# A change to a kernel

A Trainium2 kernel in Tile. Each change is traced through the code before it is run; then its result is given, and at the end why.

## The inputs

From the reference program:

~~~python
D_MODEL = 1024
BATCH = 1
SEQ = 1024
DEPTH = 2
GRID_W = 64
CTX_LEN = 256
N_MOD = 6
EPS = 1e-6
MLA_HEADS = 8
MLA_NOPE = 64
MLA_ROPE = 32
MLA_V = 64
MLA_Q_LORA = 256
MLA_KV_LORA = 128
ROPE_BASE = 10000.0
Q_BLOCK = 128
CONV_CH = 256
CONV_K = 31
HY_CH = 256
HY_ORDER = 2
HY_SHORT_K = 3
HY_EMB = 33
HY_BANDS = 16
HY_HID = 64
HY_DECAY_SLOW = 3.07
HY_DECAY_FAST = 15.35
MLA_OUT = MLA_HEADS * MLA_V
MIX_WIDTH = MLA_OUT + CONV_CH + HY_CH
OFF_KV = MLA_Q_LORA
OFF_CONV = OFF_KV + MLA_KV_LORA + MLA_ROPE
OFF_HY = OFF_CONV + 2 * CONV_CH
IN_COLS = OFF_HY + (HY_ORDER + 1) * HY_CH
N_EXPERTS = 16
EXPERT_FF = 1024
CAPACITY_FACTOR = 2
kernel_name = 'hybrid_mla_conformer_hyena_ec_block'
~~~

The reference program's inputs, by name, type and shape:

~~~text
x: float32 [1, 1024, 1024]
c: float32 [1, 1024]
ctx: float32 [1, 256, 1024]
c_ctx: float32 [1024]
mod_w: float32 [2, 1024, 6144]
mod_b: float32 [2, 6144]
norm1_g: float32 [2, 1024]
w_in: float32 [2, 1024, 1696]
q_a_g: float32 [2, 256]
w_q_b: float32 [2, 256, 768]
kv_a_g: float32 [2, 128]
w_kv_b: float32 [2, 128, 1024]
conv_dw_w: float32 [2, 31, 256]
conv_dw_b: float32 [2, 256]
conv_ln_g: float32 [2, 256]
conv_ln_b: float32 [2, 256]
hy_short_w: float32 [2, 3, 768]
hy_short_b: float32 [2, 768]
hy_w1: float32 [2, 33, 64]
hy_b1: float32 [2, 64]
hy_w2: float32 [2, 64, 64]
hy_b2: float32 [2, 64]
hy_w3: float32 [2, 64, 1024]
hy_sin_freq: float32 [2, 2, 64]
hy_decay: float32 [2, 256]
hy_skip: float32 [2, 2, 256]
group_norm_g: float32 [2, 1024]
w_out: float32 [2, 1024, 1024]
norm2_g: float32 [2, 1024]
router_w: float32 [2, 1024, 16]
w_gate: float32 [2, 16, 1024, 1024]
w_up: float32 [2, 16, 1024, 1024]
w_down: float32 [2, 16, 1024, 1024]
final_norm_g: float32 [1024]
~~~

## The kernel

This version passes the check below. Parts that the changes do not touch are left out, as marked.

~~~python
import math
from contextlib import ExitStack
from types import SimpleNamespace
import numpy as np
import concourse.bass as bass
import concourse.tile as tile
from concourse import bacc as _bacc
from concourse import mybir
from concourse.bass_utils import run_bass_kernel_spmd as _run
from concourse.masks import make_identity
F32 = mybir.dt.float32
F32R = mybir.dt.float32r
U32 = mybir.dt.uint32
AF = mybir.ActivationFunctionType
ALU = mybir.AluOpType
AX = mybir.AxisListType
# ... lines 17 to 22 stand in the diff
def _bc(ap, n):
    return bass.AP(tensor=ap.tensor, offset=ap.offset, ap=[[0, n]] + [list(x) for x in ap.ap])
def lap(parts):
    before = iter(())
    for part in parts:
        for late in part:
            yield
            if next(before, None):
                yield
            if late:
                break
        for _ in before:
            yield
        before = part
    for _ in before:
        yield
class Kernel:
    def __init__(self, nc, tc, A, out, es, dbg=None):
        self.nc, self.tc, self.A, self.out, self.dbg = nc, tc, A, out, dbg or {}
        self.T, self.S, self.V, self.G = nc.tensor, nc.scalar, nc.vector, nc.gpsimd
        self.pp = None
        self.dp = es.enter_context(tc.tile_pool(name="dram", bufs=1, space=bass.MemoryType.DRAM))
        self.cp = es.enter_context(tc.tile_pool(name="const", bufs=1))
        self.n = 0
    def pool(self, es, name, bufs=2):
        return es.enter_context(self.tc.tile_pool(name=name, bufs=bufs, reuse_waits="tile"))
    def banks(self, es, **tags):
        assert sum(tags.values()) <= 8
        self.n += 1
        pool = es.enter_context(self.tc.tile_pool(name=f"psum{self.n}", bufs=1, space=bass.MemoryType.PSUM, reuse_waits="tile"))
        def ps(tag, shape=(128, 512)):
            self.n += 1
            return pool.tile(list(shape), F32, name=f"{tag}{self.n}", tag=tag, bufs=tags[tag])
        return ps
    def t(self, pool, shape, dt, tag, bufs=None):
        self.n += 1
        return pool.tile(list(shape), dt, name=f"{tag}_{self.n}", tag=tag, bufs=bufs)
# ... lines 60 to 62 left out
    def hilo(self, hi, lo, src, eng=None):
        self.S.activation(hi, src, AF.Copy)
        (eng or self.V).tensor_tensor(lo, src, hi.bitcast(F32), ALU.subtract)
    def mm3(self, out, ah, al, bh, bl, first, last):
        mm = self.T.matmul
        mm(out, ah, bh, start=first, stop=False, skip_group_check=True)
        mm(out, ah, bl, start=False, stop=False, skip_group_check=True)
        mm(out, al, bh, start=False, stop=last, skip_group_check=True)
    def mm(self, out, a, b, first=True, last=True):
        self.T.matmul(out, a, b, start=first, stop=last, skip_group_check=True)
    def rsqrt(self, out, ss):
        n = out.shape[-1]
        self.G.tensor_scalar(out, ss, EPS, None, ALU.add)
        self.G.tensor_tensor(out, out, self.mhalf[: out.shape[0], :n], ALU.pow)
    def consts(self):
        nc, A, cp = self.nc, self.A, self.cp
# ... lines 79 to 82 left out
        self.ones = self.t(cp, [128, 64], F32, "ones")
        self.V.memset(self.ones, 1.0)
# ... lines 85 to 94 left out
        self.modd = [self.t(d, [6, 2, 1024], F32, f"modd{l}") for l in range(2)]
# ... lines 96 to 98 left out
        self.yd = [[self.t(d, [n, 128, 1280], F32, f"yd{l}{n}") for n in (3, 1, 4)] for l in range(2)]
        self.xd = [self.t(d, [1280 - 256 * l, 1024], F32, f"xd{l}") for l in range(2)]
        self.hd = [self.t(d, [1280 - 256 * l, 1024], F32, f"hd{l}") for l in range(2)]
    def mod(self, l, P, ps):
        nc, A, V = self.nc, self.A, self.V
        w_ = A["mod_w"][l].rearrange("(p k) n -> p k n", k=8)
        for v in range(0, 6, 2):
            acc = ps("macc")
# ... lines 107 to 110 left out
            for j in range(4):
                c = v * 1024 + 512 * j
                nc.scalar.dma_start(b[32 * j:32 * j + 2, :], _bc(A["mod_b"][l, c:c + 512], 2))
                vv, h = v + j // 2, 512 * (j % 2)
                if vv in (1, 4):
                    nc.scalar.dma_start(g[32 * j:32 * j + 2, :], _bc(A["norm1_g" if vv == 1 else "norm2_g"][l, h:h + 512], 2))
            for k in range(8):
                w = self.t(P, [128, 2048], F32, "mw", bufs=3)
                nc.sync.dma_start(w, w_[:, k, v * 1024:v * 1024 + 2048])
                for j in range(4):
                    self.mm(acc[32 * j:32 * j + 32, :], self.cT[:, k, :], w[:, 512 * j:512 * j + 512], k == 0, k == 7)
                yield
            V.tensor_tensor(b, acc, b, ALU.add)
            if v in (0, 4):
                r = slice(64, 128) if v == 0 else slice(0, 64)
                V.scalar_tensor_tensor(b[r], b[r], 1.0, g[r], ALU.add, ALU.mult)
            for j in range(4):
                nc.sync.dma_start(self.modd[l][v + j // 2][:, 512 * (j % 2):512 * (j % 2) + 512], b[32 * j:32 * j + 2, :])
            yield
        self.dump(f"mod{l}", self.modd[l])
    def sin(self, P, out, x, n):
        V = self.V
# ... lines 133 to 137 left out
        c2 = float(_r12(np.float64(2 * math.pi - c1)))
        c3 = 2 * math.pi - c1 - c2
        V.scalar_tensor_tensor(x, k, -c1, x, ALU.mult, ALU.add)
        V.scalar_tensor_tensor(x, k, -c2, x, ALU.mult, ALU.add)
# ... lines 142 to 144 left out
    def filter_taps(self, l, F, P, ps):
        nc, A, S, V, G = self.nc, self.A, self.S, self.V, self.G
# ... lines 147 to 167 left out
        wk = (w1, w2)
        chunks = [(c, min(512, npos - c)) for c in range(0, npos, 512)]
        for k in range(2):
            K = 33 if k == 0 else 64
# ... lines 172 to 184 left out
        for i in range(nts):
# ... lines 186 to 196 left out
            sq = self.t(P, [128, 2, 2, 256], F32, "sq", bufs=2)
# ... lines 198 to 208 left out
    def spectra(self, F, P, ps, jobs, lo_t, nk, units, mats, er_, n, nrm_i):
        nc, A, S, V, G = self.nc, self.A, self.S, self.V, self.G
# ... lines 211 to 230 left out
        for nm, s_, op in (("pe", "p", ALU.add), ("po", "p", ALU.subtract), ("qo", "q", ALU.subtract), ("qe", "q", ALU.add)):
# ... lines 232 to 247 left out
            for un, ex, m, kind, unit in units:
                if un != nm:
                    continue
                W = self.t(P, [128, 2, nk, 128], F32R, "fw", bufs=2)
# ... lines 252 to 267 left out
    def filters(self):
        A = self.A
        with ExitStack() as es:
            M = self.pool(es, "mod", 2)
# ... lines 272 to 300 left out
    def win(self, l, M):
        nc, A, S, V, G = self.nc, self.A, self.S, self.V, self.G
        last = l == 1
        with ExitStack() as es:
            H = self.pool(es, f"hT{l}", 1)
            hh = self.t(H, [128, 8, 1280], F32R, "hTh")
            hl = self.t(H, [128, 8, 1280], F32R, "hTl")
# ... lines 308 to 310 left out
            with ExitStack() as es2:
                P = self.pool(es2, f"qkv{l}", 2)
                ps = self.banks(es2, t=2, q=4, mm=2)
                wh = self.t(P, [128, 8, 448], F32R, "wth", bufs=1)
                wl = self.t(P, [128, 8, 448], F32R, "wtl", bufs=1)
                for k in range(0, 8, 2):
                    wr = self.t(P, [128, 1024], F32, "xin", bufs=4)[:, :896].rearrange("p (k n) -> p k n", k=2)
# ... lines 318 to 323 left out
                for g0, g1 in ((0, 4), (4, 8), (8, 10)):
# ... lines 325 to 327 left out
                    for i in range(g0, g1):
# ... lines 329 to 334 left out
                        junk = self.t(P, [128, 1024], F32, "junk", bufs=1)
                        st = self.t(P, [128, 1], F32, "st", bufs=4)
# ... lines 337 to 354 left out
                    for i in range(g0, g1):
                        p = ps("mm")
# ... lines 357 to 359 left out
                        st = self.t(P, [128, 2], F32, "st2", bufs=4)
# ... lines 361 to 390 left out
            with ExitStack() as es2:
# ... lines 392 to 401 left out
                for m in range(10):
                    wr = self.t(P, [128, 8, 128], F32, "wfr")
                    nc.sync.dma_start(wr, A["w_fm"][l][m])
                    wh = self.t(P, [128, 8, 128], F32R, "wfh")
                    wl = self.t(P, [128, 8, 128], F32R, "wfl")
# ... lines 407 to 409 left out
                        p = ps("mm")
# ... lines 411 to 440 left out
        S, V, G = self.S, self.V, self.G
# ... lines 442 to 454 left out
    def conv(self, l, M, P, ps):
        nc, S, V = self.nc, self.S, self.V
        acc, w2 = M["cacc"], M["cw2"]
# ... lines 458 to 480 left out
    def mla(self, l, M):
        nc, A, S, V, G = self.nc, self.A, self.S, self.V, self.G
        last = l == 1
        with ExitStack() as es:
            P = self.pool(es, f"mla{l}", 2)
            H = self.pool(es, f"hy{l}", 1)
# ... lines 487 to 495 left out
            def fixed(i):
                K = Ks[i]
# ... lines 498 to 505 left out
            def values(i):
                wr = self.t(P, [128, 512], F32, "rd", bufs=1)[:, :256]
                wh, wl = (self.t(P, [128, 2, 128], F32R, f"wq{x}", bufs=1).rearrange("p a b -> p (a b)") for x in "hl")
# ... lines 509 to 517 left out
            def prepare(h):
                K, Q, QC = Ks[h % 2], Qs[h % 2], Cs[h % 2]
# ... lines 520 to 577 left out
    def queries(self, P, ps, l, h, M, Q, QC, tab):
        nc, A, S, V, G = self.nc, self.A, self.S, self.V, self.G
        wr = M["wq"]
        wh = self.t(P, [128, 2, 128], F32R, "wqh", bufs=1)
        wl = self.t(P, [128, 2, 128], F32R, "wql", bufs=1)
# ... lines 583 to 603 left out
    def keys(self, P, ps, l, h, M, K):
        wh, wl = M["wkhl"]
# ... lines 606 to 612 left out
        V = self.V
# ... lines 614 to 633 left out
    def attend(self, P, ps, l, lanes, Vt, kts):
        nc, S, V, G = self.nc, self.S, self.V, self.G
        N = lanes[0][4]
        tail = lanes[0][0] == lanes[1][0] == 7
        st = SimpleNamespace(o=None, sums=[None, None])
        def unit(n, kt):
            u = SimpleNamespace(kt=kt, pts=[None, None], finish=None)
            s = slice(128 * kt, 128 * kt + 128)
            def score(i):
                _, K, Q, c, _, _ = lanes[i]
# ... lines 644 to 680 left out
    def heads(self, l, h, M):
        M["wk"] = self.t(M["pool"], [128, 64], F32, "wk")
        M["wq"] = self.t(M["pool"], [128, 2, 128], F32, "wq")
        self.nc.sync.dma_start(M["wk"], self.A["w_k"][l][h])
        self.nc.sync.dma_start(M["wq"], self.A["w_q"][l][h])
    def hyena(self, l, M, P, ps):
        nc, A, S, V, G = self.nc, self.A, self.S, self.V, self.G
        last = l == 1
# ... lines 689 to 702 left out
        def product(px, gt, u, w, y):
            x = px.rearrange("p (s c) -> p s c", s=2)
            m1 = self.t(P, [128, 2, 256], F32, "m1y", bufs=1)[:, :, :w]
            m2 = self.t(P, [128, 2, 256], F32, "m2y", bufs=1)[:, :, :w]
            re = gt[:, 0:3:2, :] if u == 0 else gt[:, 0:1, :].to_broadcast([128, 2, w])
            V.tensor_tensor(m1, x, re, ALU.mult)
            V.tensor_tensor(m2, x[:, ::-1, :], gt[:, 1:2, :].to_broadcast([128, 2, w]), ALU.mult)
            G.tensor_tensor(m1[:, 0], m1[:, 0], m2[:, 0], ALU.add)
            G.tensor_tensor(m1[:, 1], m1[:, 1], m2[:, 1], ALU.subtract)
            self.hilo(y[0], y[1], m1)
# ... lines 713 to 719 left out
        def halves(o, blk):
            fw, ci, si = ((("C2", "S2"), "C2i", "S2i"), (("C4", "C4"), "C4", "C4"))[blk]
            T = self.t(P, [128, 2, 2, 2, 256], F32R, "hT", bufs=2)
# ... lines 723 to 727 left out
            for ct in range(2):
# ... lines 729 to 732 left out
                else:
                    V.tensor_tensor(small[0][:, ct], f[:, 511:255:-1], f[:, 0:256], ALU.subtract)
                    V.tensor_tensor(small[1][:, ct], g[:, 255::-1], g[:, 256:512], ALU.add)
            for i in range(2):
                p = ps("hx", (128, 2, 256))
                for b in range(2):
                    for ct in range(2):
                        self.T.transpose(p[:, b, 128 * ct:128 * ct + 128], small[i][:, ct, 128 * b:128 * b + 128], self.ident)
                split(T, p, (slice(None), i))
                yield 0
            y = []
            for j in range(2):
                g = load_g(2 * blk + j, self.gd[l], o)
                p = ps("hx")
                c = slice(128 * j, 128 * j + 128)
                for i, nm in enumerate(fw):
                    for b in range(2):
                        self.mm3(p[:, 256 * i:256 * i + 256], D[nm][0][:, b, c], D[nm][1][:, b, c], T[:, 0, b, i], T[:, 1, b, i], b == 0, b == 1)
                y.append(operands())
                product(p, g, 2 * blk + j, 256, y[j])
                yield 0
            for s, Dm in ((0, D[ci]), (1, D[si])):
                acc = ps("ha", (128, 2, 256))
                for j in range(2):
                    yh, yl = y[j]
                    for ct in range(2):
                        c = slice(128 * ct, 128 * ct + 128)
                        self.mm3(acc[:, ct], yh[:, s, c], yl[:, s, c], Dm[0][:, j, :], Dm[1][:, j, :], j == 0 and ct == 0, j == 1)
                for ct in range(2):
                    e, a = EO[:, ct, s], acc[:, ct]
                    if blk == 0:
                        S.activation(e[:, 0:256], a, AF.Copy)
                    elif s == 0:
                        V.tensor_tensor(e[:, 511:255:-1], e[:, 0:256], a, ALU.subtract)
                        V.tensor_tensor(e[:, 0:256], e[:, 0:256], a, ALU.add)
                    else:
                        V.tensor_tensor(e[:, 256:512], a, e[:, 255::-1], ALU.subtract)
                        V.tensor_tensor(e[:, 0:256], e[:, 0:256], a[:, ::-1], ALU.add)
                yield 1
        def whole(o, ct, D):
            T = self.t(P, [128, 2, 4, 2, 128], F32R, "hT", bufs=2)
            for i, src in enumerate((v[:, ct, 0:512], fe[:, ct])):
                p = ps("hx", (128, 4, 128))
                for b in range(4):
                    self.T.transpose(p[:, b, :], src[:, 128 * b:128 * b + 128], self.ident)
                split(T, p, (slice(None), i))
                yield 0
            ys = []
            for j in range(4):
                g = load_g(4 + j, self.gd[l], o, slice(128 * ct, 128 * ct + 128))
                p = ps("hx")[:, 0:256]
                c = slice(128 * j, 128 * j + 128)
                for b in range(4):
                    self.mm3(p, D[b][0][:, 0, c], D[b][1][:, 0, c], T[:, 0, b], T[:, 1, b], b == 0, b == 3)
                if j % 2 == 0:
                    y = operands()
                ys.append([x[:, :, 128 * (j % 2):128 * (j % 2) + 128] for x in y])
                product(p, g, 4 + j, 128, ys[j])
                yield 0
            e, q = EO[:, ct, 0], EO[:, ct, 1]
            for s in range(2):
                acc = ps("ha")
                for j, (yh, yl) in enumerate(ys):
                    self.mm3(acc, yh[:, s], yl[:, s], D[j][0][:, 0], D[j][1][:, 0], j == 0, j == 3)
                if s == 0:
                    V.tensor_tensor(q, q, acc, ALU.add)
                    yield 1
                else:
                    V.tensor_tensor(e, e, acc[:, ::-1], ALU.add)
            y = v[:, ct]
            V.tensor_tensor(y[:, 0:512], e, q, ALU.add)
            V.tensor_tensor(y[:, 1023:511:-1], e, q, ALU.subtract)
            for h in range(2):
                s = slice(512 * h, 512 * h + 512)
# ... lines 807 to 810 left out
        def context(o):
            T = self.t(P, [128, 2, 2, 256], F32R, "hT", bufs=2)
            da, db = table(A["k_dctx"][:, :, 0:3]), table(A["k_dctx"][:, :, 3:6])
            dc = [tuple(x[:, m % 3] for x in (da, db)[m // 3]) for m in range(6)]
            for ct in range(2):
                s = v[:, ct, 1024:1280]
                V.tensor_tensor(cx[:, 0, ct], s[:, 0:128], s[:, 255:127:-1], ALU.add)
                V.tensor_tensor(cx[:, 1, ct], s[:, 0:128], s[:, 255:127:-1], ALU.subtract)
            p = ps("hx", (128, 2, 256))
            for i in range(2):
                for ct in range(2):
                    self.T.transpose(p[:, i, 128 * ct:128 * ct + 128], cx[:, i, ct], self.ident)
            split(T, p, ())
            yield 0
            y = []
            for u, cd, sd, dc_, ds_ in ((0, 0, 1, 0, 1), (1, 2, 3, 1, 0)):
                g = load_g(u, self.gdc, o)
                p = ps("hx")
                for s, m, i in ((0, cd, dc_), (1, sd, ds_)):
                    self.mm3(p[:, 256 * s:256 * s + 256], dc[m][0], dc[m][1], T[:, 0, i], T[:, 1, i], True, True)
                y.append(operands())
                product(p, g, u, 256, y[u])
                yield 0
            pq = ps("ha")
            for u, ic, is_ in ((0, 4, 5), (1, 2, 3)):
                yh, yl = y[u]
                for ct in range(2):
                    c = slice(128 * ct, 128 * ct + 128)
                    for s, m in ((0, ic), (1, is_)):
                        a = 256 * ct + 128 * (s if u == 0 else 1 - s)
                        self.mm3(pq[:, a:a + 128], yh[:, s, c], yl[:, s, c], dc[m][0], dc[m][1], u == 0 and s == 0 and ct == 0, u == 1)
# ... lines 842 to 845 left out
            for ct in range(2):
                a = cx[:, 0, ct]
                S.activation(a, pq[:, 256 * ct + 128:256 * ct + 256], AF.Copy)
# ... lines 849 to 851 left out
                V.tensor_tensor(y[:, 255:127:-1], b, a, ALU.subtract)
                V.tensor_tensor(y, y, x[:, ct], ALU.mult)
            yield 1
        def parts(o):
            for ct in range(2):
                V.tensor_tensor(fe[:, ct], v[:, ct, 511::-1], v[:, ct, 512:1024], ALU.add)
                V.tensor_tensor(v[:, ct, 0:512], v[:, ct, 0:512], v[:, ct, 1023:511:-1], ALU.subtract)
# ... lines 859 to 862 left out
                yield whole(o, ct, D)
            if not last:
                yield context(o)
        for o in range(2):
            yield from lap(parts(o))
        for ct in range(2):
            nc.sync.dma_start(self.yd[l][2][2 + ct][:, :n], v[:, ct, :n])
    def wout(self, l, R):
# ... lines 871 to 931 stand in the diff
                    src = self.xd[0][128 * i:128 * i + 128]
# ... lines 933 to 961 stand in the diff
                        self.T.transpose(p[:, k, :], h.rearrange("p (f k) -> p k f", k=8)[:, 4 * b + k, :], self.ident)
                    S.activation(hT[:, 4 * b:4 * b + 4, :], p, AF.Copy)
                pl = ps("rt")
# ... lines 965 to 978 stand in the diff
        S, V = self.S, self.V
        ts = slice(8, 10) if s else slice(0, 8)
        lg, aff = R["lg"][:, ts, :], R["aff"][:, ts, :]
        n = lg.shape[1]
        mx = self.t(R["pool"], [128, n], F32, f"rmx{s}")
        row = lambda x: x.unsqueeze(2).to_broadcast([128, n, 16])
        V.tensor_reduce(mx, lg, AX.X, ALU.max)
        V.tensor_tensor(aff, lg, row(mx), ALU.subtract)
# ... lines 987 to 989 left out
        V.tensor_tensor(aff, aff, row(mx), ALU.mult)
    def selected(self, R, s):
        G = self.G
        ts = slice(8, 10) if s else slice(0, 8)
        aff, rhs = R["aff"][:, ts, :], R["rhs"][:, ts]
        for j in range(2):
            G.tensor_copy(rhs[:, :, :, j], self.tid[:, ts].unsqueeze(2).to_broadcast(list(aff.shape)))
        G.tensor_copy(rhs[:, :, :, 2], aff)
        G.tensor_tensor(rhs[:, :, :, 3], aff, rhs[:, :, :, 2].bitcast(F32), ALU.subtract)
    def route_ctx(self, R, ps, ar, wk):
        V = self.V
        self.affinities(R, 1)
        p = ps("rt")
        for i in range(2):
            self.T.transpose(p[0:16, 128 * i:128 * i + 128], R["aff"][:, 8 + i, :], self.ident)
        V.tensor_copy(ar, p[0:16, :256])
        m8 = self.t(R["pool"], [16, 8], F32, "m8c")
        for r in range(4):
            V.max(m8, ar if r == 0 else wk)
            V.match_replace(wk, m8, ar if r == 0 else wk, -1.0)
        V.tensor_scalar(wk, wk, -1.0, None, ALU.is_equal)
        V.tensor_tensor_scan(ar, wk, wk, 0.0, ALU.add, ALU.bypass)
        V.tensor_tensor(ar, ar, wk, ALU.mult)
        p = ps("rt")
        for i in range(2):
            self.T.transpose(p[:, 16 * i:16 * i + 16], ar[:, 128 * i:128 * i + 128], self.ident[0:16, 0:16])
        V.tensor_copy(R["slot"][:, 8:10, :].rearrange("p a b -> p (a b)"), p[:, :32])
        self.selected(R, 1)
    def route(self, R, ps, tag, P):
        V = self.V
        self.affinities(R, 0)
        flat = lambda x: x.rearrange("p a b -> p (a b)")
        t = lambda nm, n=128: self.t(P, [128, n], F32, nm, bufs=1)
        ar, wk, so, mv, a, b = (t("ro" + c) for c in "arsmxy")
        p = ps(tag)
        self.T.transpose(p[:, 0:128], flat(R["aff"][:, 0:8, :]), self.ident)
        V.tensor_copy(ar, p[:, 0:128])
        for r in range(16):
            c = slice(8 * r, 8 * r + 8)
            V.max(so[:, c], ar if r == 0 else wk)
            if r < 15:
                V.match_replace(wk, so[:, c], ar if r == 0 else wk, -1.0)
# ... lines 1032 to 1042 left out
        self.mm(p[0:16, 0:128], self.ident[0:32, 16:32], so[0:32])
# ... lines 1044 to 1047 left out
        self.mm(p[:, 0:1], R["same"][0:16, :], th[0:16, 0:1])
        V.tensor_copy(th[:, 1:2], p[:, 0:1])
        V.tensor_scalar(a, ar, th[:, 1:2], None, ALU.is_gt)
        V.tensor_scalar(b, ar, th[:, 1:2], None, ALU.is_equal)
# ... lines 1052 to 1054 left out
        self.mm(p[:, 0:1], R["same"], th[:, 2:3], True, False)
        self.mm(p[:, 0:1], R["before"], th[:, 3:4], False, True)
# ... lines 1057 to 1062 left out
        self.mm(p[:, 0:1], R["before"], th[:, 5:6])
# ... lines 1064 to 1067 left out
        self.T.transpose(p[:, 0:128], mv, self.ident)
        V.tensor_copy(flat(R["slot"][:, 0:8, :]), p[:, 0:128])
        self.selected(R, 0)
    def moe(self, l, R):
        nc, A, S, V, G = self.nc, self.A, self.S, self.V, self.G
        last = l == 1
        with ExitStack() as es:
            P = self.pool(es, f"moe{l}", 2)
            PB = self.pool(es, f"raw{l}", 1)
            PT = self.pool(es, f"top{l}", 1)
            loads = 0
            ps = self.banks(es, acc=6, dt=2) if last else self.banks(es, acc=4, dt=2, cx=2)
            g2 = self.t(P, [128, 1024], F32, "g2l", bufs=1)
            nc.sync.dma_start(g2, _bc(self.modd[l][5, 0], 128))
            if not last:
                g2c = self.t(P, [64, 512], F32, "g2c", bufs=1)
                nc.sync.dma_start(g2c[0:32, :], _bc(self.modd[l][5, 1, 0:512], 32))
                nc.sync.dma_start(g2c[32:64, :], _bc(self.modd[l][5, 1, 512:1024], 32))
            iota = self.t(P, [128, 128], F32, "iota", bufs=1)
            nc.sync.dma_start(iota, A["k_iota"])
            half = self.t(P, [64, 1], F32, "half", bufs=1)
            nc.sync.dma_start(half, A["k_half"])
# ... lines 1090 to 1096 stand in the diff
                                R["slot"][:, 0:8, e:e + 1].to_broadcast([128, 8, 128]), ALU.is_equal)
                p = ps("dt")
                for i in range(8):
                    self.mm(p[:, 0:4], oh[:, i, :], R["rhs"][:, i, e, :], i == 0, i == 7)
                idx = d["idx"] = self.t(P, [128, 1], U32, "idx", bufs=3)
                V.tensor_copy(idx, p[:, 0:1])
                gl = self.t(P, [128, 2], F32, "gl", bufs=2)
                V.tensor_copy(gl, p[:, 2:4])
                d["gate"] = self.t(P, [128, 1], F32, "gate", bufs=3)
# ... lines 1106 to 1108 left out
            def fetch_ctx(e):
                d = E[e]
                p = ps("dt")
                ohc = self.t(P, [128, 2, 64], F32R, "ohc", bufs=1)
                for q in range(2):
                    V.tensor_tensor(ohc[:, :, 32 * q:32 * q + 32], iota[:, 0:32].unsqueeze(1).to_broadcast([128, 2, 32]),
                                    R["slot"][:, 8:10, e:e + 1].to_broadcast([128, 2, 32]), ALU.is_equal)
                for i in range(2):
                    self.mm(p[0:64, 4:8], ohc[:, i, :], R["rhs"][:, 8 + i, e, :], i == 0, i == 1)
                idc = self.t(P, [64, 1], U32, "idc", bufs=2)
                V.tensor_copy(idc, p[0:64, 4:5])
                d["idc2"] = self.t(P, [64, 1], U32, "idc2", bufs=3)
                V.scalar_tensor_tensor(d["idc2"], p[0:64, 4:5], 2.0, half, ALU.mult, ALU.add)
                glc = self.t(P, [64, 2], F32, "glc", bufs=2)
                V.tensor_copy(glc, p[0:64, 6:8])
                d["gatec"] = self.t(P, [64, 1], F32, "gatec", bufs=3)
                G.tensor_tensor(d["gatec"], glc[:, 0:1], glc[:, 1:2], ALU.add)
                d["xgc"] = self.t(P, [32, 1024], F32, "xgc", bufs=1)
                G.indirect_dma_start(d["xgc"], None, self.hd[l], bass.IndirectOffsetOnAxis(ap=idc[0:32, :], axis=0))
            def tokens(e):
                d = E[e]
                xh = self.t(P, [128, 8, 128], F32R, "xh")
                xl = self.t(P, [128, 8, 128], F32R, "xl")
                for b in range(2):
                    p = ps("dt", (128, 4, 128))
                    for k in range(4):
# ... lines 1135 to 1141 stand in the diff
                d["xc"] = self.t(P, [128, 8, 32], F32, "xcT")
                p = ps("dt")
                for k in range(8):
                    self.T.transpose(p[:, 32 * k:32 * k + 32], d["xgc"].rearrange("p (f k) -> p k f", k=8)[:, k, :], self.ident[0:32, 0:32])
                S.activation(d["xc"].rearrange("p a b -> p (a b)"), p[:, 0:256], AF.Copy)
# ... lines 1147 to 1156 stand in the diff
                for kk in range(4):
                    wh = self.t(P, [128, 1024], F32R, "mwh", bufs=4 if last else 6)
                    wl = self.t(P, [128, 1024], F32R, "mwl", bufs=4 if last else 6)
                    self.hilo(wh, wl, w[:, kk, :], G if kk < early else V)
                    k = 4 * kh + kk
                    for c in range(2):
                        d = slice(512 * c, 512 * c + 512)
                        self.mm3(accs[c], x[0][:, k, :], x[1][:, k, :], wh[:, d], wl[:, d], k == 0, k == 7)
            def raw(e, m, kh):
                return E[e]["raw"][m + (2 * kh if e == 0 else 0)]
            def up(e, kh, m):
                d = E[e]
                if kh == 0:
                    d.setdefault("acc", []).append([ps("acc") for _ in range(2)])
                if e > 0:
                    if m == 0:
                        d["raw"] = []
                    d["raw"].append(weights(("w_gate", "w_up")[m], e, kh))
                product(raw(e, m, kh), kh, d["x"], d["acc"][m], (4, 2)[m] if e == 0 and kh == 0 else 0)
            def up_ctx(e, kh):
                d = E[e]
                if kh == 0:
                    d["pc"] = ps("cx")
                for kk in range(4):
                    k = 4 * kh + kk
                    for m in range(2):
                        for c in range(2):
                            r = 32 * (2 * m + c)
                            self.mm(d["pc"][r:r + 32, :], d["xc"][:, k, :], raw(e, m, kh)[:, kk, 512 * c:512 * c + 512], k == 0, k == 7)
            def hidden(e):
                d = E[e]
                h = self.t(P, [128, 1024], F32, "hff", bufs=1)
                for c in range(2):
                    s = slice(512 * c, 512 * c + 512)
                    sg = self.t(P, [128, 512], F32, "sg")
                    S.activation(sg, d["acc"][0][c], AF.Silu)
                    V.tensor_tensor(h[:, s], sg, d["acc"][1][c], ALU.mult)
                hh = self.t(P, [128, 8, 128], F32R, "hh2", bufs=1)
                hl = self.t(P, [128, 8, 128], F32R, "hl2", bufs=1)
                for b in range(2):
                    p = ps("dt", (128, 4, 128))
                    for k in range(4):
                        self.T.transpose(p[:, k, :], h.rearrange("p (f k) -> p k f", k=8)[:, 4 * b + k, :], self.ident)
                    self.hilo(hh[:, 4 * b:4 * b + 4, :], hl[:, 4 * b:4 * b + 4, :], p)
                d["h"] = (hh, hl)
            def hidden_ctx(e):
# ... lines 1203 to 1210 left out
                for k in range(8):
                    self.T.transpose(p[0:64, k, :], hc.rearrange("p (f k) -> p k f", k=8)[:, k, :], self.ident[0:64, 0:64])
                S.activation(hcT[0:64], p[0:64, :, 0:32], AF.Copy)
                S.activation(hcT[64:128], p[0:64, :, 32:64], AF.Copy)
            def down(e):
                d = E[e]
                acc = [ps("dt") for _ in range(2)]
                ws = []
                for kh in range(2):
                    w = weights("w_down", e, kh)
                    product(w, kh, d["h"], acc)
                    ws.append(w)
                y = self.t(P, [128, 1024], F32, "ymoe", bufs=1)
                for c in range(2):
                    s = slice(512 * c, 512 * c + 512)
                    V.scalar_tensor_tensor(y[:, s], acc[c], d["gate"], g2[:, s], ALU.mult, ALU.mult)
                G.indirect_dma_start(self.xd[l], bass.IndirectOffsetOnAxis(ap=d["idx"], axis=0), y, None, compute_op=ALU.add)
                if last:
                    return
                pc = ps("cx")
                for kh in range(2):
                    for kk in range(2):
                        for hf in range(2):
                            for c in range(2):
                                r = 32 * (2 * hf + c)
                                k = 4 * kh + 2 * hf + kk
                                self.mm(pc[r:r + 32, :], d["hc"][:, k, :], ws[kh][:, 2 * hf + kk, 512 * c:512 * c + 512],
                                        kh == 0 and kk == 0, kh == 1 and kk == 1)
                yc = self.t(P, [64, 512], F32, "yc", bufs=1)
                S.activation(yc, pc[64:128, :], AF.Copy)
                V.tensor_tensor(yc, pc[0:64, :], yc, ALU.add)
                V.scalar_tensor_tensor(yc, yc, d["gatec"], g2c, ALU.mult, ALU.mult)
# ... lines 1243 to 1254 stand in the diff
                if e < 15:
                    fetch(e + 1)
                if e < 16:
                    up(e, 0, 0)
                if e > 0:
                    hidden(e - 1)
                    if not last:
# ... lines 1262 to 1268 stand in the diff
                if e < 16:
                    up(e, 1, 0)
# ... lines 1271 to 1277 stand in the diff
        nc, A, S, V, G = self.nc, self.A, self.S, self.V, self.G
        with ExitStack() as es:
            P = self.pool(es, "fin", 4)
            g = self.t(P, [128, 1024], F32, "fg", bufs=1)
            nc.sync.dma_start(g, _bc(A["final_norm_g"], 128))
            for i in range(8):
                x = self.t(P, [128, 1024], F32, "fx", bufs=8)
                nc.sync.dma_start(x, self.xd[1][128 * i:128 * i + 128])
                junk = self.t(P, [128, 1024], F32, "fj")
                st = self.t(P, [128, 1], F32, "fs")
                r = self.t(P, [128, 1], F32, "fr")
                S.activation(junk, x, AF.Square, scale=1.0 / 32, accum_out=st)
                self.rsqrt(r, st)
# ... lines 1291 to 1293 left out
    def run(self, stop=None):
# ... lines 1295 to 1301 left out
        for l in range(2):
            with ExitStack() as es:
                MP = self.pool(es, f"mix{l}", 1)
                M = {"pool": MP, "kr": self.t(MP, [128, 1280], F32R, "kr"),
# ... lines 1306 to 1316 left out
            with ExitStack() as es:
                RP = self.pool(es, f"rt{l}", 1)
                R = {"pool": RP, "lg": self.t(RP, [128, 10, 16], F32, "lg"), "aff": self.t(RP, [128, 10, 16], F32, "aff"),
                     "slot": self.t(RP, [128, 10, 16], F32, "slot"), "rhs": self.t(RP, [128, 10, 16, 4], F32R, "rhs")}
                for nm in ("same", "before"):
                    R[nm] = self.t(RP, [128, 128], F32, f"rows_{nm}")
                    self.nc.sync.dma_start(R[nm], self.A["k_" + nm])
                self.wout(l, R)
                if stop == f"wo{l}":
                    return
                self.moe(l, R)
# ... lines 1328 to 1340 left out
def _constants():
# ... lines 1342 to 1351 left out
    k["k_sel2"], k["k_sel16"] = s2, s16
# ... lines 1353 to 1360 left out
    k["k_tid"] = ii(1280, dtype=np.float32).reshape(10, 128).T.copy()
# ... lines 1362 to 1365 left out
    row, col = np.repeat(ii(16, dtype=np.float32), 64), np.tile(ii(64, dtype=np.float32), 16)
    inv = np.float32(10000.0) ** (-ii(0, 16, 2, dtype=np.float32) / np.float32(16))
    ang = np.stack([row[:, None] * inv, col[:, None] * inv], axis=1).astype(np.float32)
# ... lines 1369 to 1371 left out
    tab = np.ones((128, 1024), np.float32)
    tab[64:96] = cr.T
    tab[96:128] = sr.T
# ... lines 1375 to 1377 left out
    for n in (1024, 256):
# ... lines 1379 to 1386 left out
        zs.append(z[pos].T)
        ts.append(-t[pos].reshape(n // 128, 128).T)
    k["k_zT"] = np.concatenate(zs, axis=1).copy()
    k["k_tneg"] = np.concatenate(ts, axis=1).copy()
    def filt(n, blocks, k2, plain):
# ... lines 1392 to 1397 left out
        for kk in even + odd + [k2]:
            outs.append(cosm(kk))
        alt = np.where(ii(128) % 2 == 0, 1.0, -1.0)
        for i, kk in enumerate(even + odd):
# ... lines 1402 to 1404 left out
            outs.append(m if i < plain else m * alt)
# ... lines 1406 to 1420 left out
    def dct(h):
# ... lines 1422 to 1424 left out
        c2 = np.cos(pi * (((2 * t + 1) * m) % (4 * h)) / (2 * h))
        mm = np.where(m == 0, h, m)
# ... lines 1427 to 1432 left out
    c4, s4, c2, s2, c2i, s2i = dct(256)
    for nm, m in (("C4", c4), ("C2", c2), ("S2", s2), ("C2i", c2i), ("S2i", s2i)):
        k["k_" + nm] = _mat(m)
    c4, s4, c2, s2, c2i, s2i = dct(128)
# ... lines 1437 to 1440 left out
    I = {k: np.ascontiguousarray(np.asarray(v)) for k, v in I.items()}
# ... lines 1442 to 1474 left out
    A = {n: nc.dram_tensor(f"in_{n}_dram", v.shape, mybir.dt.from_np(v.dtype), kind="ExternalInput").ap()
         for n, v in a.items()}
# ... lines 1477 to 1481 left out
~~~

## The check

Each version is built for the chip and then run in the instruction-level simulator with its race detector on. The run must end, and the outputs must be finite and agree with the reference within bounds. A version can fail by a data race, a semaphore race, a deadlock, NaN or inf, wrong values, a read of memory that it has not written, or a refusal by the build. The simulator fills memory that was never written with NaN and refuses most reads of bytes that still belong to an earlier tile. Tile gives a tile its slot at its first write; tiles of one tag take their slots in the order in which the code first writes them, while other ready work may be reordered; a deadlock over slots is found when the kernel is built.

## Change 1, to the kernel above

~~~diff
--- before.py
+++ after.py
@@ -17,6 +17,7 @@
 EPS = 1e-6
 ATT_SCALE = 96.0 ** -0.5
 NPT = 16
+NPT_RAW = 4
 SLACK, DEN = 8, 3
 WOR = 3
 PADW = 15 + 1024 + 15 + 256 + 15
@@ -871,61 +872,82 @@
         nc, A, S, V, G = self.nc, self.A, self.S, self.V, self.G
         last = l == 1
         nt = 8 if last else 10
+        W = 128 if last else 256
         with ExitStack() as es:
-            PR = self.pool(es, f"worows{l}", 1)
             PO = self.pool(es, f"woo{l}", 1)
-            P = self.pool(es, f"wo{l}", 2)
-            PJ = PR if last else P
-            ps = self.banks(es, st=1, rt=1, tp=2, mm=4)
-            rows = {}
-            for s in range(1 if last else 2):
-                for v in (2, 4, 3):
-                    r = self.t(PR, [128, 1024], F32, f"row{v}_{s}", bufs=1)
-                    nc.gpsimd.dma_start(r, _bc(self.modd[l][v, s], 128))
-                    rows[v, s] = r
-            if last:
-                junk, h = self.t(PJ, [128, 1024], F32, "wjunk", bufs=1), self.t(PJ, [128, 1024], F32, "h2", bufs=2)
+            P = self.pool(es, f"woy{l}", 2)
+            PW = self.pool(es, f"wow{l}", 1) if last else None
+            PX = self.pool(es, f"wox{l}", 2)
+            PW = PW or self.pool(es, f"wow{l}", 1)
+            ps = self.banks(es, tp=1, mm=5, rt=1, st=1)
             gn = self.t(PO, [128, 8], F32, "gn", bufs=1)
             nc.sync.dma_start(gn, A["gn_cols"][l])
             rw = self.t(PO, [128, 8, 32], F32, "rw", bufs=1)
-            V.memset(rw, 0.0)
-            nc.sync.dma_start(rw[:, :, 0:16], A["router_w"][l].rearrange("(p k) e -> p k e", k=8))
             sel16 = self.t(PO, [128, 16], F32, "sel16", bufs=1)
-            nc.sync.dma_start(sel16, A["k_sel16"])
             wh, wl = [None] * 8, [None] * 8
-            for k in (4, 5, 6, 7, 0, 1, 2, 3):
-                wr = self.t(PO, [128, 1024], F32, "wor", bufs=3 - l)
-                nc.sync.dma_start(wr, A["w_o"][l][:, k, :])
-                wh[k], wl[k] = (self.t(PO, [128, 1024], F32R, f"wo{x}{k}", bufs=1) for x in "hl")
-                S.activation(wh[k], wr, AF.Copy, scale=gn[:, k:k + 1])
-                V.scalar_tensor_tensor(wl[k], wr, gn[:, k:k + 1], wh[k].bitcast(F32), ALU.mult, ALU.subtract)
-            for i in list(range(8, nt)) + list(range(8)):
+            def row():
+                return self.t(PO, [128, 1024], F32, "xres", bufs=3)
+            def weights(ks, pool):
+                for k in ks:
+                    wr = row()
+                    nc.sync.dma_start(wr, A["w_o"][l][:, k, :])
+                    wh[k], wl[k] = (self.t(pool, [128, 1024], F32R, f"wo{x}{k}", bufs=1) for x in "hl")
+                    S.activation(wh[k], wr, AF.Copy, scale=gn[:, k:k + 1])
+                    V.scalar_tensor_tensor(wl[k], wr, gn[:, k:k + 1], wh[k].bitcast(F32), ALU.mult, ALU.subtract)
+            groups = ((0, 4, 512), (4, 6, 256), (6, 8, 256))
+            Y, T = {}, {}
+            def source(n):
+                y = self.t(P, [128, 8, W], F32, "yin", bufs=2)
+                yh, yl = (self.t(P, [128, 8, W], F32R, nm) for nm in ("yhh", "yll"))
+                for j, a, b in ((2, 4, 8), (0, 0, 3), (1, 3, 4)):
+                    q = G if j == 1 and n == 0 else nc.sync
+                    q.dma_start(y[:, a:b], self.yd[l][j].rearrange("k p t -> p k t")[:, :, n:n + W])
+                    self.hilo(yh[:, a:b], yl[:, a:b], y[:, a:b])
+                sq3 = self.t(P, [128, 4, W], F32, "ysq3")
+                sq = self.t(P, [128, 4, W], F32, "ysq", bufs=1)
+                S.activation(sq, y[:, 4:8], AF.Square)
+                G.tensor_tensor(sq3[:, 1:3], sq[:, 0:4:2], sq[:, 1:4:2], ALU.add)
+                sq = self.t(P, [128, 4, W], F32, "ysq", bufs=1)
+                S.activation(sq, y[:, 0:4], AF.Square)
+                G.tensor_tensor(sq3[:, 0:4:3], sq[:, 0:2], sq[:, 2:4], ALU.add)
+                G.tensor_tensor(sq3[:, 0], sq3[:, 0], sq3[:, 3], ALU.add)
+                return yh, yl, sq3
+            def scales(sq3, c, gs):
+                n = len(gs)
+                p = ps("st")
+                st, r = (self.t(P, [128, n], F32, f"{x}{n}") for x in ("st", "rst"))
+                for j, g in enumerate(gs):
+                    self.mm(p[:, j:j + 1], sq3[:, g, c:c + 128], self.ones[:, 0:1])
+                V.tensor_scalar(st, p[:, 0:n], 1.0 / groups[gs[0]][2], None, ALU.mult)
+                self.rsqrt(r, st)
+                return r
+            def product(y, g, c, d):
+                a, b, _ = groups[g]
+                p = ps("mm")
+                yh, yl, _ = y
+                for k in range(a, b):
+                    self.mm3(p, yh[:, k, c:c + 128], yl[:, k, c:c + 128], wh[k][:, d], wl[k][:, d], k == a, k == b - 1)
+                return p
+            def channels(i):
+                n = 128 * i
+                if n % W == 0:
+                    Y[n] = Y.get(n) or source(n)
+                c = n % W
+                y = Y[n - c]
+                r = scales(y[2], c, (1, 2))
+                t = self.t(PX, [128, 1024], F32, "wt1")
+                for c2 in range(2):
+                    d = slice(512 * c2, 512 * c2 + 512)
+                    pg = [product(y, g, c, d) for g in (1, 2)]
+                    S.activation(t[:, d], pg[0], AF.Copy, scale=r[:, 0:1])
+                    V.scalar_tensor_tensor(t[:, d], pg[1], r[:, 1:2], t[:, d], ALU.mult, ALU.add)
+                T[i] = t
+            def heads(i):
                 s = int(i >= 8)
-                if i % 2 == 0:
-                    y = self.t(P, [128, 8, 256], F32, "yin", bufs=2 - l)
-                    yh, yl = (self.t(P, [128, 8, 256], F32R, nm) for nm in ("yhh", "yll"))
-                    for j, a, b in ((2, 4, 8), (0, 0, 3), (1, 3, 4)):
-                        nc.sync.dma_start(y[:, a:b], self.yd[l][j].rearrange("k p t -> p k t")[:, :, 128 * i:128 * i + 256])
-                        self.hilo(yh[:, a:b], yl[:, a:b], y[:, a:b])
-                    sq3 = self.t(P, [128, 4, 256], F32, "ysq3", bufs=1)
-                    sq = self.t(P, [128, 4, 256], F32, "ysq", bufs=1)
-                    S.activation(sq, y[:, 4:8], AF.Square)
-                    G.tensor_tensor(sq3[:, 1:3], sq[:, 0:4:2], sq[:, 1:4:2], ALU.add)
-                    sq = self.t(P, [128, 4, 256], F32, "ysq", bufs=1)
-                    S.activation(sq, y[:, 0:4], AF.Square)
-                    G.tensor_tensor(sq3[:, 0:4:3], sq[:, 0:2], sq[:, 2:4], ALU.add)
-                    G.tensor_tensor(sq3[:, 0], sq3[:, 0], sq3[:, 3], ALU.add)
-                c = 128 * (i % 2)
-                pst = ps("st")
-                groups = ((0, 4, 512), (4, 6, 256), (6, 8, 256))
-                st = self.t(P, [128, 3], F32, "st3")
-                for g in range(3):
-                    self.mm(pst[:, g:g + 1], sq3[:, g, c:c + 128], self.ones[:, 0:1])
-                for g, (a, b, w) in enumerate(groups):
-                    V.tensor_scalar(st[:, g:g + 1], pst[:, g:g + 1], 1.0 / w, None, ALU.mult)
-                r = self.t(P, [128, 3], F32, "rst3")
-                self.rsqrt(r, st)
-                x = self.t(P, [128, 1024], F32, "xres", bufs=2)
+                c = 128 * i % W
+                t, y = T[i], Y[128 * i - c]
+                r = scales(y[2], c, (0,))
+                x = row()
                 if l == 0:
                     src = A["x"][128 * i:128 * i + 128] if not s else A["ctx"][128 * (i - 8):128 * (i - 8) + 128]
                 else:
@@ -933,29 +955,20 @@
                 nc.sync.dma_start(x, src)
                 for c2 in range(2):
                     d = slice(512 * c2, 512 * c2 + 512)
-                    pg = []
-                    for a, b, _ in (groups[1], groups[2], groups[0]):
-                        p = ps("mm")
-                        for k in range(a, b):
-                            self.mm3(p, yh[:, k, c:c + 128], yl[:, k, c:c + 128], wh[k][:, d], wl[k][:, d], k == a, k == b - 1)
-                        pg.append(p)
-                    t1 = self.t(P, [128, 512], F32, "wt1")
-                    S.activation(t1, pg[0], AF.Copy, scale=r[:, 1:2])
-                    V.scalar_tensor_tensor(t1, pg[1], r[:, 2:3], t1, ALU.mult, ALU.add)
-                    V.scalar_tensor_tensor(t1, pg[2], r[:, 0:1], t1, ALU.mult, ALU.add)
-                    V.tensor_tensor(t1, t1, rows[2, s][:, d], ALU.mult)
-                    V.tensor_tensor(x[:, d], t1, x[:, d], ALU.add)
+                    p = product(y, 0, c, d)
+                    V.scalar_tensor_tensor(t[:, d], p, r, t[:, d], ALU.mult, ALU.add)
+                    V.tensor_tensor(t[:, d], t[:, d], rows[2, s][:, d], ALU.mult)
+                    V.tensor_tensor(x[:, d], t[:, d], x[:, d], ALU.add)
                 nc.sync.dma_start(self.xd[l][128 * i:128 * i + 128], x)
-                junk = self.t(PJ, [128, 1024], F32, "wjunk", bufs=1)
+                h = self.t(PX, [128, 1024], F32, "h2", bufs=2 - l)
                 s1 = self.t(P, [128, 1], F32, "s1")
                 r1 = self.t(P, [128, 1], F32, "r1")
-                S.activation(junk, x, AF.Square, scale=1.0 / 32, accum_out=s1)
+                S.activation(h, x, AF.Square, scale=1.0 / 32, accum_out=s1)
                 self.rsqrt(r1, s1)
-                h = self.t(PJ, [128, 1024], F32, "h2", bufs=2)
                 V.scalar_tensor_tensor(h, x, r1, rows[4, s], ALU.mult, ALU.mult)
                 V.tensor_tensor(h, h, rows[3, s], ALU.add)
                 nc.sync.dma_start(self.hd[l][128 * i:128 * i + 128], h)
-                hT = self.t(P, [128, 8, 128], F32, "h2T")
+                hT = self.t(PX, [128, 8, 128], F32, "h2T", bufs=2 - l)
                 for b in range(2):
                     p = ps("tp", (128, 4, 128))
                     for k in range(4):
@@ -965,14 +978,34 @@
                 for k in range(8):
                     j = k % 4
                     self.mm(pl[32 * j:32 * j + 32, 0:128], rw[:, k, :], hT[:, k, :], k < 4, k >= 4)
-                lp = self.t(P, [128, 128], F32, "lpart")
+                lp = self.t(PX, [128, 128], F32, "lpart")
                 V.tensor_copy(lp, pl[:, 0:128])
                 pl2 = ps("rt")
                 self.mm(pl2[:, 0:16], lp, sel16)
                 V.tensor_copy(R["lg"][:, i, :], pl2[:, 0:16])
-                if i == 9:
-                    ar, wk = (self.t(P, [16, 256], F32, n, bufs=1) for n in ("arc", "wkc"))
-                    self.route_ctx(R, ps, ar, wk)
+            Y[0] = source(0)
+            weights((4, 5, 6, 7), PW)
+            channels(0)
+            channels(1)
+            weights((0, 1, 2, 3), PX)
+            rows = {}
+            for s in range(1 if last else 2):
+                for v in (2, 4, 3):
+                    r = self.t(PX, [128, 1024], F32, f"row{v}_{s}", bufs=1)
+                    nc.gpsimd.dma_start(r, _bc(self.modd[l][v, s], 128))
+                    rows[v, s] = r
+            G.memset(rw, 0.0)
+            nc.sync.dma_start(rw[:, :, 0:16], A["router_w"][l].rearrange("(p k) e -> p k e", k=8))
+            nc.sync.dma_start(sel16, A["k_sel16"])
+            for i in range(nt):
+                heads(i)
+                if i == 7:
+                    self.route(R, ps, "st", PX)
+                if i + 2 < nt:
+                    channels(i + 2)
+            if not last:
+                ar, wk = (self.t(PX, [16, 256], F32, n, bufs=1) for n in ("arc", "wkc"))
+                self.route_ctx(R, ps, ar, wk)
         self.dump(f"xm{l}", self.xd[l])
         self.dump(f"h2{l}", self.hd[l])
     def affinities(self, R, s):
@@ -1090,7 +1123,7 @@
             E = [dict() for _ in range(16)]
             def fetch(e):
                 d = E[e]
-                if not last and e > 0:
+                if not last:
                     fetch_ctx(e)
                 oh = self.t(P, [128, 8, 128], F32R, "oh", bufs=1)
                 V.tensor_tensor(oh, iota.unsqueeze(1).to_broadcast([128, 8, 128]),
@@ -1135,7 +1168,7 @@
                         self.T.transpose(p[:, k, :], d["xg"].rearrange("p (f k) -> p k f", k=8)[:, 4 * b + k, :], self.ident)
                     self.hilo(xh[:, 4 * b:4 * b + 4, :], xl[:, 4 * b:4 * b + 4, :], p)
                 d["x"] = (xh, xl)
-                if not last and e > 0:
+                if not last:
                     tokens_ctx(e)
             def tokens_ctx(e):
                 d = E[e]
@@ -1147,10 +1180,10 @@
             def weights(nm, e, kh):
                 nonlocal loads
                 loads += 1
-                if last and loads % 8 in (1, 2):
-                    w = self.t(PT, [128, 4, 1024], F32, "raw", bufs=2)
+                if last and (loads - 1) % 7 < NPT_RAW:
+                    w = self.t(PT, [128, 4, 1024], F32, "raw", bufs=NPT_RAW)
                 else:
-                    w = self.t(PB, [128, 4, 1024], F32, "raw", bufs=5 if last else 4)
+                    w = self.t(PB, [128, 4, 1024], F32, "raw", bufs=7 - NPT_RAW if last else 4)
                 nc.sync.dma_start(w, A[nm][l, e].rearrange("(p k) n -> p k n", k=8)[:, 4 * kh:4 * kh + 4, :])
                 return w
             def product(w, kh, x, accs, early=0):
@@ -1243,12 +1276,6 @@
                 G.indirect_dma_start(self.xd[l].rearrange("t (h f) -> (t h) f", h=2),
                                      bass.IndirectOffsetOnAxis(ap=d["idc2"], axis=0), yc, None, compute_op=ALU.add)
             E[0]["raw"] = [weights(nm, 0, kh) for kh in range(2) for nm in ("w_gate", "w_up")]
-            if not last:
-                fetch_ctx(0)
-                tokens_ctx(0)
-                up_ctx(0, 0)
-                up_ctx(0, 1)
-            self.route(R, ps, "acc", P)
             fetch(0)
             tokens(0)
             for e in range(17):
@@ -1262,7 +1289,7 @@
                         hidden_ctx(e - 1)
                 if e < 16:
                     up(e, 0, 1)
-                    if not last and e > 0:
+                    if not last:
                         up_ctx(e, 0)
                 if e > 0:
                     down(e - 1)
@@ -1271,7 +1298,7 @@
                     if e < 15:
                         tokens(e + 1)
                     up(e, 1, 1)
-                    if not last and e > 0:
+                    if not last:
                         up_ctx(e, 1)
         self.dump(f"xo{l}", self.xd[l])
     def final(self):
~~~

### Trace

1. The hunks in order.
- Constants: `NPT_RAW = 4` is added.
- `wout`: pools become `PO`, `P`, `PX`, `PW`. Banks become `tp=1, mm=5, rt=1, st=1`. Loading moves into `weights(ks, pool)`, source rows into `source(n)` with width W (256, or 128 when last). Each tile's work splits into `channels(i)` (groups 1, 2) and `heads(i)` (group 0, residual, norm, router). Tags: xres (3), yin, yhh, yll, ysq3, ysq, wt1, h2, h2T, st1, st2, rst1, rst2.
- End of `wout`: `route` runs after `heads(7)` on tag "st" with `PX`; `route_ctx` runs last.
- `moe`: expert 0's context work joins the common path; the raw weights rotate over 4 slots of `PT` and 3 of `PB`; `route` leaves.

2. Names and closures. `heads` reads `rows`, which is assigned in `wout` after the def but before the loop calls it. `channels(0)` and `channels(1)` run before `rows` exists and do not read it. They use `wh[4..7]` through groups 1 and 2 = (4,6), (6,8), filled by `weights((4, 5, 6, 7), PW)` just above. `wh[0..3]` are filled before `heads(0)`. `gn` is loaded before the first `weights`. `Y.get(n) or source(n)` tests a 3-tuple, which is true. `rw` and `sel16` are tiled early but written before `heads(0)`: `G.memset(rw, 0.0)`, the DMA over 16 columns, and the `k_sel16` DMA. No name is read ahead of its writer.

3. Indices, l=0 (W=256). `channels(0)`: n=0, c=0, `Y[0]` already made. `channels(1)`: n=128, c=128, Y[0]. `channels(2)`: source(256). `channels(8)`: source(1024) reads columns 1024:1280 of a 1280-wide `yd`. `heads(9)`: c=1152%256=128, Y[1024]. For l=1 (W=128), c is always 0 and n ends at 896. Every column read lies within the `:n` range the mixers store.

4. Are the mean squares still right? `sq3[:, 1:3]` holds y4+y5 and y6+y7; `sq3[:, 0]` gets y0+y2 plus y1+y3. `scales(…, (1, 2))` divides by `groups[1][2]`=256, and `(0,)` by 512. `r[:, 0:1]` scales group 1 and `r[:, 1:2]` group 2; the [128,1] `r` in `heads` scales group 0. That is the old sum in the same order: wt1 = p1·r1 + p2·r2 + p0·r0, then row 2, then x. The values agree.

5. Could slots deadlock? wt1 has 2: T[0], T[1] are written first, then the loop runs `heads(0)`, `channels(2)`. T[2] needs T[0] released; its last reader is in `heads(0)`, which depends on nothing in `channels(2)`. Middle trip i=4: `heads(4)`, then T[6] takes T[4]'s slot. At the end, i+2 < nt stops.
yhh/yll with 2 slots, l=0: source(512) comes in `channels(4)`, after `heads(2)`, and replaces Y[0], last used in `heads(1)`. l=1: source(256) in `channels(2)` replaces Y[0], last used in `heads(0)`. ysq3 likewise has 2. ysq has 1, and its first tile is read by the Pool add before the second is written.
xres (3) carries eight weight rows, then x: each row is consumed by operations printed before the next need. h2 with 1 slot in l=1 is released by its store and the transposes of the same tile. Each wait points at earlier code, so no cycle forms here.

6. PSUM. The sum is 1+5+1+1=8, meeting the assert. A `channels` half holds two mm banks. tp with one bank serializes b=0 and b=1. `pl` is copied to `lp` before `pl2` is written on rt. In `scales` each column is a start-and-stop group; the Trainium skill states that a first matmul clears bits over the bank but not data, so column 0 survives column 1's start. `pl` starts each of its four quadrants once for k<4 and accumulates for k>=4.

7. `h` as the Square output: `S.activation(h, x, …)`, then the VectorE write `scalar_tensor_tensor(h, x, r1, …)` overwrites it. Same tile, so the write-after-write is ordered by tile tracking, and the data path through `r1` orders it too.

8. `route` on a one-bank tag. The printed uses rebind or reuse one `p`: transpose, copy to `ar`, later `p[0:16, 0:128]`, then one-column sums each copied out. Lines 1032–1067 are partly left out, so whether two tiles of the tag live together there is unseen; nothing printed holds two. It runs after `heads(7)`, when `lg[:, 0:8]` is written by eight `V.tensor_copy(R["lg"][:, i, :], …)`. `same` and `before` are loaded in `run` before `wout`. `route_ctx` runs after `heads(9)` and touches 8:10.

9. Space, l=0, bytes per partition.
New: PO 32+1024+64+12288=13408. P: 3·16384+8192+4096+384 small=61824. PW 32768. PX: wt1 8192, weights 32768, rows 24576, h2 8192, h2T 8192, lpart 1024, arc/wkc 2048, six route tiles 3072=88064. Sum 196064 plus unseen small route tiles such as `th`.
Old: PR 24576, PO 78944, P 93440 (yin/yhh/yll 49152, squares 8192, xres 8192, wt1 4096, wjunk 4096, h2 8192, h2T 8192, lpart 1024, small 256, arc/wkc 2048). Sum 196960.
So the new total is 896 bytes lower before the unseen ones; `th` needs one small padded slot by its printed columns up to 5:6. Layer 1 is far smaller, with halved yin, yhh and yll.

10. `moe` raw rotation, last: loads 1–4 go to PT, 5–7 to PB, 8–11 to PT. E[0]'s four rows fill PT until `up(0,1,1)`. Iteration e=1 loads 5, 6 (gate, up), 7, 8 (down 0); load 8 reuses PT's first slot, whose readers were in e=0. Later rows are consumed by the product right after their load. 4+3=7 slots equal the old 2+5. No hold crosses seven loads after E[0].

11. Expert 0's context, l=0. `fetch(0)` calls `fetch_ctx(0)`, which reads slot and rhs made by `route_ctx`. `tokens(0)` calls `tokens_ctx(0)`, so the single xgc is read before `fetch(1)` gathers again. `up_ctx(0, 0)` follows `up(0,0,1)` and reads `raw(0, m, 0)` = raw[0], raw[1]; `up_ctx(0,1)` reads raw[2], raw[3], matching the load order gate0, up0, gate1, up1. Down loads in e=1 wait for those raw slots, whose readers lie in e=0. xcT has 2: `tokens(1)` comes before `up_ctx(0,1)` and takes the second slot; `tokens(2)` comes in e=1, after it. cx has 2: pc(0) lives to `hidden_ctx(0)` in e=1, before `up_ctx(1,0)`; `down(0)` takes another. `hidden_ctx`'s start is left out, but expert 0 now has the pattern that experts 1–15 had. gatec and idc2 (3): fetch(3) in e=2 reuses expert 0's, read by `down(0)` in e=1.

12. Engine legality. `q = G if j == 1 and n == 0` issues a plain F32 to F32 copy from GpSimd, which the Trainium skill gives as a source of software-generated DMAs. Pool adds and the memset touch SBUF only; `rsqrt` on Pool reads `st`, an SBUF tile already evacuated by VectorE.

13. Weighing. No fault was met. The riskiest new access is T[i] held across the two phases in two wt1 slots, closed by the order `heads(i)` before `channels(i + 2)`. Remaining doubt: unseen lines of `route` on one bank, and the layer 0 space margin. The forecast is that the version passes.

Verdict before the run: it passes the check (chance of passing: 85 in 100).

### Result

The version passed the check.

## Why change 1 passed

A near version deadlocked:

~~~text
DeadlockException: Deadlock detected!
Tile yin_2038_8909 (needed by I-8912, InstDMACopy from kernel.py::904) is waiting for a slot of tag 'yin' of pool 'woy0' (bufs=2); all of that tag's slots are held by yin_1934_8393, yin_1986_8651.
Tile ysq_1939_8409 (needed by I-8410, InstActivation from kernel.py::911) is waiting for a slot of tag 'ysq' of pool 'woy0' (bufs=1); all of that tag's slots are held by ysq_1938_8406.
Tile ysq3_1937_8405 (needed by I-8408, InstTensorTensor from kernel.py::909) is waiting for a slot of tag 'ysq3' of pool 'woy0' (bufs=1); all of that tag's slots are held by ysq3_1870_8162.
[cut]
~~~

From that version to this one:

~~~diff
--- before.py
+++ after.py
@@ -904,5 +904,5 @@
                     q.dma_start(y[:, a:b], self.yd[l][j].rearrange("k p t -> p k t")[:, :, n:n + W])
                     self.hilo(yh[:, a:b], yl[:, a:b], y[:, a:b])
-                sq3 = self.t(P, [128, 4, W], F32, "ysq3", bufs=1)
+                sq3 = self.t(P, [128, 4, W], F32, "ysq3")
                 sq = self.t(P, [128, 4, W], F32, "ysq", bufs=1)
                 S.activation(sq, y[:, 4:8], AF.Square)
~~~

The place that the near version broke is `sq3`. `channels(i)` reads it for groups 1 and 2; `heads(i)` reads it again for group 0, after `channels(i + 1)`. The line that holds is `sq3 = self.t(P, [128, 4, W], F32, "ysq3")`, two slots from the pool's default.

Layer 0: `source(256)` runs inside `channels(2)`, after `heads(0)` but before `heads(1)`, the last reader of `Y[0]`. With two slots it takes the free one. `source(512)`, in `channels(4)`, follows `heads(1)`.

The near version had `bufs=1`. Counting the increments of `self.n` from `ysq3_1870` (`source(0)`) through `heads(0)` ends at 1933, so `yin_1934` and `ysq3_1937` belong to `source(256)`. The message has 1937 waiting on 1870. Likely cycle: `channels(2)` needs 1937 before it can first write its "st" bank; `heads(1)` needs a later "st" tile, and tiles of one tag are first written in code order; 1870 is released only by `heads(1)`. The `ysq` and `yin` waits follow: the Pool add cannot release `ysq_1938`, so the second Square never reads `yin_1934`. The rule of first writes is the one stated under "The check"; the message shows only the waits. Layer 1 with one slot, where `source(128)` precedes `heads(0)`, would likely lock too (not run).

On a chip. No chip run of this version is shown, and a pass in the simulator leaves that open.

The trace in hindsight. Step 5 decided it: two slots for `yhh`, `yll`, then "ysq3 likewise has 2", with the replacing `source` placed after the last `heads` in both layers. It did not ask what one slot would do, and step 13 ranked `wt1` as riskiest; the near run points at `ysq3`. Steps 9 to 11 recount correctly: 196064 against 196960, and raw loads 1–4, 5–7, 8–11. Step 3's stored column range, step 8 on `route`, step 9's `th` and step 11's `hidden_ctx` rested on left-out lines. The pass settles, for the simulator, the doubts over the one-bank "st" tag in `route` and the layer 0 space.

To carry over. When a loop is split into two phases that run some tiles apart, count for every tag that the second phase still reads how many tiles are live when the next one is first written, small statistics tiles included, and check that the last reader or writer stands earlier in the code than the write that reuses its slot, or else that it depends on nothing behind that write, by data, by a slot, by the order of first writes within a tag or in any other way.
